# A change to a kernel

A Trainium2 kernel in raw Bass. Each change is traced through the code before it is run; then its result is given, and at the end why.

## The inputs

From the reference program:

~~~python
D_MODEL = 1024
BATCH = 1
SEQ = 512
DEPTH = 1
CHUNK = 64
CONV_WIDTH = 512
CONV_KERNEL = 31
RWKV_WIDTH = 512
RWKV_HEAD = 64
RWKV_HEADS = RWKV_WIDTH // RWKV_HEAD
LORA_W = 64
LORA_A = 64
LORA_G = 128
N_EXPERTS = 64
TOP_K = 8
N_GROUPS = 8
TOPK_GROUPS = 4
D_EXPERT = 256
D_SHARED = 256
ROUTED_SCALE = 2.5
EXPERT_BLOCK = 256
RMS_EPS = 1e-6
LN_EPS = 1e-5
GN_EPS = 64e-5
COL_CONV = 2 * CONV_WIDTH
COL_RWKV = 3 * RWKV_WIDTH + LORA_W + LORA_A + LORA_G
COL_GATE = 2 * D_MODEL
D_IN = COL_CONV + COL_RWKV + COL_GATE
kernel_name = 'hybrid_conv_rwkv7_moe_stream_encoder'
_drawn_inputs = setup_inputs
def setup_inputs(seed: int = 0) -> dict:
    key = jax.random.key(seed)
    keys = jax.random.split(key, 40)
    counter = [0]
    def nk():
        k = keys[counter[0]]
        counter[0] += 1
        return k
    def nrm(shape, scale):
        return jax.random.normal(nk(), shape, jnp.float32) * scale
    def gain(shape):
        return 1.0 + nrm(shape, 0.05)
    L, D, CW, RW = DEPTH, D_MODEL, CONV_WIDTH, RWKV_WIDTH
    return {
        'x': nrm((BATCH, SEQ, D), 1.0),
        'c': nrm((BATCH, D), 1.0),
        'w_ada': nrm((L, D, 6 * D), 0.5 * D ** -0.5),
        'b_ada': nrm((L, 6 * D), 0.02),
        'norm_mix_pre': gain((L, D)),
        'norm_mix_post': gain((L, D)),
        'norm_ffn_pre': gain((L, D)),
        'norm_ffn_post': gain((L, D)),
        'w_in': nrm((L, D, D_IN), D ** -0.5),
        'mu_shift': jax.random.uniform(nk(), (L, COL_RWKV), jnp.float32),
        'conv_w': nrm((L, CONV_KERNEL, CW), CONV_KERNEL ** -0.5),
        'conv_b': nrm((L, CW), 0.02),
        'conv_ln_g': gain((L, CW)),
        'conv_ln_b': nrm((L, CW), 0.02),
        'p_conv': nrm((L, CW, D), CW ** -0.5),
        'w0': nrm((L, RW), 1.0) - 1.5,
        'w2': nrm((L, LORA_W, RW), LORA_W ** -0.5),
        'a0': nrm((L, RW), 0.5),
        'a2': nrm((L, LORA_A, RW), 0.5 * LORA_A ** -0.5),
        'g2': nrm((L, LORA_G, RW), LORA_G ** -0.5),
        'k_k': 0.85 + nrm((L, RW), 0.05),
        'k_a': gain((L, RW)),
        'r_k': nrm((L, RWKV_HEADS, RWKV_HEAD), 0.1),
        'gn_g': gain((L, RW)),
        'gn_b': nrm((L, RW), 0.02),
        'p_rwkv': nrm((L, RW, D), RW ** -0.5),
        'w_o': nrm((L, D, D), D ** -0.5),
        'w_router': nrm((L, D, N_EXPERTS), D ** -0.5),
        'b_router': nrm((L, N_EXPERTS), 0.01),
        'we_gate': nrm((L, N_EXPERTS, D, D_EXPERT), D ** -0.5),
        'we_up': nrm((L, N_EXPERTS, D, D_EXPERT), D ** -0.5),
        'we_down': nrm((L, N_EXPERTS, D_EXPERT, D), D_EXPERT ** -0.5),
        'ws_gate': nrm((L, D, D_SHARED), D ** -0.5),
        'ws_up': nrm((L, D, D_SHARED), D ** -0.5),
        'ws_down': nrm((L, D_SHARED, D), D_SHARED ** -0.5),
    }
def setup_inputs(seed=0):
    import zlib
    import numpy as np
    out = dict(_drawn_inputs(seed))
    spreads = {}
    factors = {'norm_ffn_post': 4.123, 'conv_b': 2.874, 'conv_ln_b': 3.646, 'k_k': 3.247, 'gn_b': 5.184}
    for name, (base, spread) in spreads.items():
        noise = np.random.default_rng([zlib.crc32(name.encode()), seed]).standard_normal(out[name].shape)
        drawn = base * np.exp(spread * noise) if base else spread * noise
        out[name] = __import__('jax').numpy.asarray(drawn.astype(out[name].dtype))
    for name, factor in factors.items():
        out[name] = (out[name] * factor).astype(out[name].dtype)
    return out
~~~

## The kernel

This version passes the check below. Parts that the changes do not touch are left out, as marked.

~~~python
from contextlib import ExitStack
import concourse.bass as bass
from concourse import mybir
F32 = mybir.dt.float32
F32R = mybir.dt.float32r
BF16 = mybir.dt.bfloat16
I32 = mybir.dt.int32
U32 = mybir.dt.uint32
ALU = mybir.AluOpType
ACT = mybir.ActivationFunctionType
AX = mybir.AxisListType
P = 128
D = 1024
S = 512
KD = D // P
NT = S // P
# ... lines 17 to 20 left out
HEADS, HD = 8, 64
# ... lines 22 to 25 left out
NE, NG, PER, TOPK, TOPG = 64, 8, 8, 8, 4
DE = 256
SCALE = 2.5
RMS_EPS, LN_EPS, GN_EPS = 1e-6, 1e-5, 64e-5
DECAY = float(0.6065306597126334)
N = 512
class Link:
    def __init__(self, engine, semaphore):
        self.engine, self.semaphore, self.count = engine, semaphore, 0
    def sign(self, instruction):
        self.count += 1
        instruction.then_inc(self.semaphore, 1)
        return self.count
    def wait(self, count=None):
        self.engine.wait_ge(self.semaphore, self.count if count is None else count)
    def __call__(self, instruction):
        self.sign(instruction)
        self.wait()
class Memory:
    def __init__(self, nc, stack):
        self.nc, self.stack, self.semaphores = nc, stack, []
    def sb(self, name, shape, dtype=F32):
        return self.stack.enter_context(self.nc.sbuf_tensor(name, shape, dtype))
    def bank(self, name, shape=None):
        return self.stack.enter_context(self.nc.psum_tensor(name, shape or [P, N], F32))
    def sem(self, name):
        self.semaphores.append(self.nc.alloc_semaphore(name=name))
        return self.semaphores[-1]
# ... lines 54 to 85 left out
FIRST = 4
DIRECT = 2
# ... lines 88 to 94 left out
def project(nc, w, keep, mix):
    with ExitStack() as stack:
# ... lines 97 to 100 left out
            x = mf.sb("x1", [P, NT, D])
# ... lines 102 to 114 left out
        mean_sq = m.sb("mean_sq", [P, NT])
        rstd = m.sb("rstd1", [P, NT])
        sums = m.sb("sums1", [P, NT])
# ... lines 118 to 126 left out
        s_sq, s_rstd = m.sem("p1_squares"), m.sem("p1_rstd")
# ... lines 128 to 138 left out
        s_v, s_a = m.sem("p1_vector_chain"), m.sem("p1_scalar_chain")
        s_glu = m.sem("p1_glu")
        block = stack.enter_context(nc.Block())
# ... lines 142 to 147 left out
        for _, width in IN_SLICES:
# ... lines 149 to 166 left out
        def _(sp):
            sp.dma_start(crow[:, :], w["c"][0].rearrange("(r n) -> r n", n=P)).then_inc(s_crow, 16)
            sp.dma_start(wide[0:ADA, :], w["b_ada"][0].rearrange("(r n) -> r n", n=N)).then_inc(s_wide, 16)
            for g, name in enumerate(GAINS):
                sp.dma_start(wide[ADA + 2 * g:ADA + 2 * g + 2, :],
                              w[name][0].rearrange("(r n) -> r n", n=N)).then_inc(s_wide, 16)
            sp.dma_start(x[:, :, :], w["x"][0].rearrange("(t p) d -> p t d", p=P)).then_inc(s_x, 16)
            for n, (kind, i) in enumerate(STREAM):
                if n >= RING1:
                    free_wait(sp, STREAM[n - RING1])
                if kind == "ada":
                    at, width, source = i * N, N, w["w_ada"][0]
                else:
                    (at, width), source = IN_SLICES[i], w["w_in"][0]
                sp.dma_start(ring[:, n % RING1, :, 0:width],
                             source[:, at:at + width].rearrange("(k p) n -> p k n", p=P)).then_inc(
                                 s_slot[n % RING1], 16)
        @block.gpsimd
        def _(pool):
            pool.memset(keep.ident[:, :], 0.0).then_inc(s_const, 1)
            pool.memset(keep.ones[:, :], 1.0).then_inc(s_const, 1)
            pool.memset(keep.power[:, :], -0.5).then_inc(s_const, 1)
            pool.memset(upad[:, :, 0:CK - 1], 0.0).then_inc(s_const, 1)
            pool.wait_ge(s_const, 4)
            pool.affine_select(out=keep.ident[:, :], in_=keep.ident[:, :], compare_op=ALU.not_equal, fill=1.0,
                               base=0, pattern=[[-1, P]], channel_multiplier=1).then_inc(s_const, 1)
            pool.wait_ge(s_sq, 1)
            pool.tensor_tensor(rstd[:, :], mean_sq[:, :], keep.power[:, 0:NT], ALU.pow).then_inc(s_rstd, 1)
            for b in range(len(Z_TILES) // 2):
                pool.wait_ge(s_whi, b + 1)
                pool.tensor_tensor(pair(ring_lo, b), pair(ring, b), exact(w_hi[:, b % 2, :, :]), ALU.subtract).then_inc(s_wlo, 1)
        @block.scalar
        def _(act):
# ... lines 200 to 210 left out
            for t in range(NT):
                sq = act.activation(hT[:, 2 * t:2 * t + 2, :], x[:, t, :].rearrange("p (a b) -> p a b", b=S), ACT.Square, accum_out=sums[:, t:t + 1])
# ... lines 213 to 218 left out
            def gain_copy(i):
                if has_gain(i):
                    act.wait_ge(s_gain, gains_to(i) + 1)
                    act.activation(keep.mod[:, i * N:i * N + N], pg[:, :], ACT.Copy).then_inc(s_adag, 1)
            for i in range(FIRST):
                gain_copy(i)
                for k in range(2 * i, 2 * i + 2):
                    act.wait_ge(s_ht, k + 1)
                    act.activation(hT[:, k, :], pt[k % 2][:, :], ACT.Copy).then_inc(s_hA, 1)
            def split(b):
# ... lines 229 to 231 left out
                act.activation(w_hi[:, b % 2, :, :], pair(ring, b), ACT.Copy).then_inc(s_whi, 1)
            split(0)
            act.wait_ge(s_colV, 1)
            for k in range(KD):
                act.activation(h_hi[:, k, :], hT[:, k, :], ACT.Identity, scale=modcol[:, KD + k:KD + k + 1],
                               bias=modcol[:, k:k + 1]).then_inc(s_hhi, 1)
            split(1)
            act.wait_ge(s_vec, 2)
            for n, (s, t) in enumerate(Z_TILES):
# ... lines 241 to 243 left out
                if kind == "rwkv":
                    act.activation(mix.zr[:, i, :], z[:, :], ACT.Copy,
                                   scale=keep.one_minus_mu[:, i:i + 1]).then_inc(s_zA, 1)
                elif kind == "value":
                    act.activation(upad[:, i, CK - 1:], z[:, :], ACT.Copy).then_inc(s_zA, 1)
# ... lines 249 to 261 left out
        def _(pe):
            pe.wait_ge(s_const, 5)
            pe.wait_ge(s_crow, 16)
            pe.transpose(pg[:, 0:KD], crow[:, :], keep.ident[0:KD, 0:KD]).then_inc(s_cT, 1)
# ... lines 266 to 314 left out
            pe.transpose(pt[0][:, P:P + N_TAP], trows[:, :], keep.ident[0:N_TAP, 0:N_TAP]).then_inc(s_vecT, 1)
# ... lines 316 to 321 left out
            for n, (s, t) in enumerate(Z_TILES):
# ... lines 323 to 331 left out
                cs = slice(n % 2 * P, n % 2 * P + P)
# ... lines 333 to 346 left out
        def _(dve):
# ... lines 348 to 351 left out
            for t in range(1, NT, 2):
                nc.vector.tensor_scalar(x[:, t, :], x[:, t, :], rstd[:, t:t + 1], None, ALU.mult).then_inc(s_xV, 1)
            dve.wait_ge(s_silu, 1)
            def ada_partial(i):
# ... lines 356 to 359 left out
                first = DIRECT if i < FIRST else 0
# ... lines 361 to 401 left out
            def conv_taps(first, end):
                for product in range(first, end):
# ... lines 404 to 409 left out
                    else:
                        link.wait(done[r])
# ... lines 412 to 434 left out
def rwkv(nc, w, keep, mix):
    with ExitStack() as stack:
# ... lines 437 to 458 left out
        X, XT = m.sb("X", [P, HEADS, P]), m.sb("XT", [P, HEADS, P])
# ... lines 460 to 465 left out
        bank = [m.bank(f"b{i}") for i in range(8)]
# ... lines 467 to 484 left out
        s_cm, s_cmV, s_cd, s_csq = (m.sem(f"p2_conv_{n}") for n in ("sums", "mean", "centred", "squared"))
# ... lines 486 to 488 left out
        s_v, s_a, s_g = m.sem("p2_vector_chain"), m.sem("p2_scalar_chain"), m.sem("p2_pool_chain")
        s_tokp, s_tok = m.sem("p2_tok_turned"), m.sem("p2_tok_ready")
        s_pair, s_pairV = m.sem("p2_pair_products"), m.sem("p2_pair_masked")
# ... lines 492 to 499 left out
        block = stack.enter_context(nc.Block())
# ... lines 501 to 513 left out
        def _(sp):
            sp.dma_start(loras[0:LORA_W, :], w["w2"][0]).then_inc(s_w, 16)
            sp.dma_start(loras[LORA_W:P, :], w["a2"][0]).then_inc(s_w, 16)
            sp.dma_start(g2[:, :], w["g2"][0]).then_inc(s_w, 16)
        @block.gpsimd
        def _(pool):
# ... lines 520 to 524 left out
            link.wait()
# ... lines 526 to 537 left out
            for c in range(NT):
                for u in range(4):
                    heads, _ = unit(u)
# ... lines 541 to 552 left out
        def _(act):
# ... lines 554 to 556 left out
            for j, (dst, bias) in enumerate(((sg, "w0"), (aB, "a0"), (gate_r, None))):
                for r in range(RT_):
                    act.wait_ge(s_lora, RT_ * j + r + 1)
                    if bias:
                        act.activation(dst[:, r, :], bank[r][:, :], ACT.Sigmoid, bias=vcol(bias, r)).then_inc(s_loraA, 1)
                    else:
                        act.activation(dst[:, r, :], bank[r][:, :], ACT.Copy).then_inc(s_loraA, 1)
                if j == 0:
                    for r in range(RT_):
                        act.wait_ge(s_kk, r + 1)
                        act.activation(bonus[:, r, :], A[:, r, :], ACT.Square).then_inc(s_kksq, 1)
# ... lines 568 to 570 left out
            for r in range(RT_):
                link.wait(r + 1)
                act.activation(bonus[:, r, :], bonus[:, r, :], ACT.Exp, scale=-0.5).then_inc(s_kkroot, 1)
            for r in range(RT_):
                act.wait_ge(s_cc, r + 1)
                if r == 0:
                    act.activation(mid_e[:, :, :], mid[:, :, :], ACT.Exp, scale=-DECAY).then_inc(s_mid, 1)
                act.activation(ep[:, r, :], cum[:, r, :], ACT.Exp, scale=-DECAY).then_inc(s_e1, 1)
                act.activation(sg[:, r, :], sg[:, r, :], ACT.Exp, scale=-DECAY).then_inc(s_e3, 1)
                act.wait_ge(s_e1, r + 1)
                act.activation(cum[:, r, :], cum[:, r, :], ACT.Exp, scale=DECAY).then_inc(s_e2, 1)
            def tokens(c, i):
# ... lines 583 to 585 left out
                act.activation(tok[:, c % 2, i, :], bank[(6, 7, 6)[i]][:, :], ACT.Copy).then_inc(s_tok, 1)
            def conv_root():
                act.wait_ge(s_cvarV, 1)
                count = link.sign(act.activation(conv_stat[:, :], conv_stat[:, :], ACT.Ln))
                link.wait(count)
                act.activation(conv_stat[:, :], conv_stat[:, :], ACT.Exp, scale=-0.5).then_inc(s_croot, 1)
            for i in range(3):
                tokens(0, i)
            for c in range(NT):
                for lv in range(STEPS):
                    for g in range(2):
# ... lines 597 to 600 left out
                        act.activation(Z[:, lv % 2, 4 * g:4 * g + 4, :], bank[g][:, :].rearrange("p (h t) -> p h t", h=4),
                                       ACT.Copy).then_inc(s_zA, 1)
                        if lv == 0 and g == 0:
# ... lines 604 to 608 left out
                            for q in range(2):
                                act.activation(G[:, q, :, :], bank[6 + q][:, 0:RT_ * HD].rearrange("p (r v) -> p r v", r=RT_),
                                               ACT.Copy).then_inc(s_GA, 1)
                    if c == 0 and 1 <= lv <= RT_:
                        act.wait_ge(s_cd, lv)
                        act.activation(conv_tmp[:, lv - 1, :], co[:, lv - 1, :], ACT.Square).then_inc(s_csq, 1)
                    elif c == 2 and lv < RT_:
                        act.wait_ge(s_cn, lv + 1)
                        act.wait_ge(s_cvar, 1)
                        act.activation(conv_tmp[:, lv, :], co[:, lv, :], ACT.Sigmoid, bias=vcol("conv_ln_b", lv),
                                       scale=vcol("conv_ln_g", lv)).then_inc(s_csig, 1)
# ... lines 620 to 623 left out
                for q in range(2):
                    act.activation(zr[HD * q:HD * q + HD, 0:4, c * P:(c + 1) * P],
                                   bank[2 + q][HD * q:HD * q + HD, :].rearrange("p (r t) -> p r t", r=RT_),
                                   ACT.Copy).then_inc(s_YA, 1)
# ... lines 628 to 630 left out
        def _(pe):
# ... lines 632 to 677 left out
            for c in range(NT):
                ts = slice(c * P, (c + 1) * P)
                B_tok, K_tok, V_tok = (tok[:, c % 2, i, :] for i in range(3))
                for u in range(4):
                    _, q = unit(u)
# ... lines 683 to 700 left out
                    mm.then_inc(s_pair, 1)
                for lv in range(STEPS):
                    n = c * STEPS + lv
                    for g in range(2):
# ... lines 705 to 711 left out
                        for h in range(4 * g, 4 * g + 4):
                            cs = slice((h % 4) * P, (h % 4 + 1) * P)
# ... lines 714 to 717 left out
                    for g in range(2):
# ... lines 719 to 724 left out
                        for h in range(4 * g, 4 * g + 4):
                            cs = slice((h % 4) * P, (h % 4 + 1) * P)
# ... lines 727 to 739 left out
                if c < LAST_C:
                    for r in range(RT_):
                        cs = slice(r * P, (r + 1) * P)
# ... lines 743 to 761 left out
        def _(dve):
# ... lines 763 to 788 left out
            for r in range(RT_):
                link.wait(done[r])
                done[r] = link.sign(V.tensor_copy(mid[:, r, :], cum[:, r, P // 2 - 1::P]))
            for r in range(RT_):
                link.wait(done[r])
                chunks = cum[:, r, :].rearrange("p (c t) -> p c t", c=NT)
                done[r] = link.sign(V.tensor_tensor(chunks, chunks, wide(mid[:, r, :].unsqueeze(2), [P, NT, P]), ALU.subtract))
            for r in range(RT_):
                link.wait(done[r])
# ... lines 798 to 805 left out
            for r in range(RT_):
                link.wait(done[r])
# ... lines 808 to 812 left out
            for r in range(RT_):
                link.wait(done[r])
                done[r] = link.sign(V.tensor_tensor(aB[:, r, :], aB[:, r, :], A[:, r, :], ALU.mult))
            for r in range(RT_):
                link.wait(done[r])
                V.scalar_tensor_tensor(out=bonus[:, r, :], in0=k_[:, r, :], scalar=vcol("r_k", r), in1=r_[:, r, :],
                                       op0=ALU.mult, op1=ALU.mult).then_inc(s_rk, 1)
            link.wait()
# ... lines 821 to 830 left out
            link.wait()
# ... lines 832 to 835 left out
            for c in range(NT):
                for u in range(4):
                    heads, q = unit(u)
                    dve.wait_ge(s_pair, 4 * c + u + 1)
# ... lines 840 to 844 left out
                    first = link.sign(V.tensor_tensor(X[:, heads, :], bank[4 + q][:, 0:2 * P].rearrange("p (h t) -> p h t", h=2),
                                                      wide(low1[:, :].unsqueeze(1), [P, 2, P]), ALU.mult))
                    second = link.sign(V.tensor_tensor(XT[:, heads, :], products[:, :, 0:P], wide(masks[:, 0:1, :], [P, 2, P]),
# ... lines 848 to 851 left out
                    link.wait(first)
                    V.tensor_tensor(X[:, heads, :], X[:, heads, :], one, ALU.add).then_inc(s_x2, 1)
                    link.wait(second)
# ... lines 855 to 896 left out
                link.wait()
# ... lines 898 to 903 left out
def merge(nc, w, keep, mix):
    with ExitStack() as stack:
# ... lines 906 to 909 left out
        sq = m.sb("sq3", [P, RT_, S])
        stat = m.sb("stat3", [P, S])
        headones = m.sb("headones3", [P, P])
        sums = m.sb("sums3", [P, 2, NT, 2])
        mean_sq, rstd = m.sb("mean_sq3", [P, 2, NT]), m.sb("rstd3", [P, 2, NT])
        bank = [m.bank(f"c{i}") for i in range(8)]
        co, y, gates, vec = mix.co, mix.zr[:, 0:4, :], mix.gates, keep.vec
        s_pc, s_pr, s_wo, s_x = (m.sem(f"p3_{n}_in") for n in ("p_conv", "p_rwkv", "w_o", "x"))
# ... lines 918 to 920 left out
        s_sq = m.sem("p3_squared")
# ... lines 922 to 924 left out
        s_y = m.sem("p3_rwkv_out")
        s_p = m.sem("p3_projected")
        s_pV = m.sem("p3_projected_taken")
        s_o = m.sem("p3_out_projected")
        s_oA = m.sem("p3_out_squares")
        s_r = m.sem("p3_rstd")
# ... lines 931 to 933 left out
        s_st = m.sem("p3_stored")
        s_v, s_a = m.sem("p3_vector_chain"), m.sem("p3_scalar_chain")
        block = stack.enter_context(nc.Block())
# ... lines 937 to 941 left out
        def _(sp):
            sp.dma_start(p_conv[:, :, :], w["p_conv"][0].rearrange("(k p) n -> p k n", p=P)).then_inc(s_pc, 16)
            sp.dma_start(p_rwkv[:, :, :], w["p_rwkv"][0].rearrange("(k p) n -> p k n", p=P)).then_inc(s_pr, 16)
            sp.dma_start(w_o[:, :, :], w["w_o"][0].rearrange("(k p) n -> p k n", p=P)).then_inc(s_wo, 16)
            sp.dma_start(x[:, :, :], w["x"][0].rearrange("(t p) d -> p t d", p=P)).then_inc(s_x, 16)
            for t in range(NT):
                sp.wait_ge(s_x1, t + 1)
                sp.dma_start(keep.x1_dram[t * P:(t + 1) * P, :], x[:, t, :]).then_inc(s_st, 16)
            for t in range(NT):
                sp.wait_ge(s_h2, t + 1)
                sp.dma_start(keep.h2_dram[t * P:(t + 1) * P, :], h2(t)).then_inc(s_st, 16)
            sp.wait_ge(s_st, 16 * 2 * NT)
        @block.gpsimd
        def _(pool):
            pool.memset(headones[:, :], 0.0).then_inc(s_g, 1)
            for q in range(2):
                pool.wait_ge(s_g, 1 + q)
                pool.memset(headones[HD * q:HD * q + HD, HD * q:HD * q + HD], 1.0).then_inc(s_g, 1)
            pool.wait_ge(s_g, 3)
            for j in range(2 * NT):
                kind, t = j % 2, j // 2
                pool.wait_ge(s_oA, j + 1)
                pool.tensor_tensor(rstd[:, kind, t:t + 1], mean_sq[:, kind, t:t + 1], keep.power[:, 0:1],
                                   ALU.pow).then_inc(s_r, 1)
        @block.scalar
        def _(act):
            link = Link(act, s_a)
            for r in range(RT_):
                act.wait_ge(s_d, r + 1)
                act.activation(sq[:, r, :], y[:, r, :], ACT.Square).then_inc(s_sq, 1)
# ... lines 972 to 975 left out
            for r in range(RT_):
                link.wait(logs[r])
                act.activation(sq[:, r, :], sq[:, r, :], ACT.Exp, scale=-0.5).then_inc(s_root, 1)
            for t in range(NT):
                act.wait_ge(s_o, 2 * t + 2)
                for half in range(2):
                    act.wait_ge(s_y, RT_)
                    if t or half:
                        link.wait()
                    link.sign(act.activation(stat[:, :], bank[(2 * t + half) % 4][:, :], ACT.Square,
                                             accum_out=sums[:, 0, t, half:half + 1]))
                link.wait()
                link(act.activation(mean_sq[:, 0, t:t + 1], sums[:, 0, t, 0:1], ACT.Identity, bias=sums[:, 0, t, 1:2]))
                act.activation(mean_sq[:, 0, t:t + 1], mean_sq[:, 0, t:t + 1], ACT.Copy, scale=1.0 / D,
                               bias=RMS_EPS).then_inc(s_oA, 1)
                act.wait_ge(s_x1, t + 1)
                for half in range(2):
                    link.sign(act.activation(stat[:, :], x[:, t, half * N:half * N + N], ACT.Square,
                                             accum_out=sums[:, 1, t, half:half + 1]))
                    link.wait()
                link(act.activation(mean_sq[:, 1, t:t + 1], sums[:, 1, t, 0:1], ACT.Identity, bias=sums[:, 1, t, 1:2]))
                act.activation(mean_sq[:, 1, t:t + 1], mean_sq[:, 1, t:t + 1], ACT.Copy, scale=1.0 / D,
                               bias=RMS_EPS).then_inc(s_oA, 1)
        @block.tensor
        def _(pe):
# ... lines 1001 to 1003 left out
            def square_sums():
                for r in range(RT_):
                    pe.wait_ge(s_sq, r + 1)
                    pe.matmul(bank[r][:, :], headones[:, :], sq[:, r, :], start=True, stop=True).then_inc(s_var, 1)
            for j, (p_w, src, s_in, s_ready) in enumerate(((p_conv, co, s_pc, None), (p_rwkv, y, s_pr, s_y))):
                pe.wait_ge(s_in, 16)
# ... lines 1010 to 1024 left out
            for t in range(NT):
                for half in range(2):
# ... lines 1027 to 1031 left out
                    mm.then_inc(s_o, 1)
        @block.vector
        def _(dve):
# ... lines 1035 to 1040 left out
            def gate_product(n):
                dve.wait_ge(s_p, n + 1)
                gated = V.tensor_tensor(gates[:, n, :], gates[:, n, :], bank[5 + n % 3][:, :], ALU.mult)
                if n < KD:
                    gated.then_inc(s_pV, 1)
# ... lines 1046 to 1049 left out
            for r in range(RT_):
                dve.wait_ge(s_var, r + 1)
                V.tensor_scalar(sq[:, r, :], bank[r][:, :], HD * GN_EPS, None, ALU.add).then_inc(s_varV, 1)
                if r < 3:
                    gate_product(r)
            for r in range(RT_):
# ... lines 1056 to 1060 left out
                V.tensor_tensor(y[:, r, :], y[:, r, :], mix.gate_r[:, r, :], ALU.mult).then_inc(s_y, 1)
# ... lines 1062 to 1066 left out
            for t in range(NT):
                dve.wait_ge(s_r, 2 * t + 1)
                gt, g2row, shift = keep.mod[:, 2 * D:3 * D], keep.mod[:, 4 * D:5 * D], keep.mod[:, 3 * D:4 * D]
                for half in range(2):
                    cs = slice(half * N, half * N + N)
                    link.sign(V.scalar_tensor_tensor(out=h2(t)[:, cs], in0=bank[(2 * t + half) % 4][:, :],
                                                     scalar=rstd[:, 0, t:t + 1], in1=gt[:, cs], op0=ALU.mult, op1=ALU.mult))
                link.wait()
                V.tensor_tensor(x[:, t, :], x[:, t, :], h2(t), ALU.add).then_inc(s_x1, 1)
                dve.wait_ge(s_r, 2 * t + 2)
# ... lines 1077 to 1081 left out
NO_TOKEN, NO_ROW = 8 * S, 16 * S * TOPK
BIG = 1e30
def route(nc, w, keep, moe):
    with ExitStack() as stack:
        m = Memory(nc, stack)
        spare = [0]
        def old(*shape):
# ... lines 1089 to 1092 left out
            assert spare[0] <= 5 * D
# ... lines 1094 to 1105 left out
        wsd, wr, g8 = old(2, D), old(KD, NE), old(NT, NG, 8)
        scores, biased, sel, gated, left, rank, resets = (old(NT, NE) for _ in range(7))
# ... lines 1108 to 1114 left out
        colf, before = m.sb("colf4", [P, P]), m.sb("before", [P, P])
        cnt, more, ends, done_, part = (old(NE) for _ in range(5))
        bf = m.sb("bf", [P, 4])
        bank = [m.bank(f"d{i}") for i in range(8)]
        s_h, s_wr, s_ws = [m.sem(f"p4_h2_{t}_in") for t in range(NT)], m.sem("p4_router_in"), m.sem("p4_shared_in")
# ... lines 1120 to 1127 left out
        s_v = m.sem("p4_vector_chain")
        block = stack.enter_context(nc.Block())
        @block.sync
        def _(sp):
            for t in range(NT):
                sp.dma_start(h2[:, t, :], keep.h2_dram[t * P:(t + 1) * P, :]).then_inc(s_h[t], 16)
            sp.dma_start(wr[:, :, :], w["w_router"][0].rearrange("(k p) n -> p k n", p=P)).then_inc(s_wr, 16)
            sp.dma_start(br[:, :], w["b_router"][0].rearrange("(a n) -> a n", a=1).to_broadcast([P, NE])).then_inc(s_wr, 16)
            for j, name in enumerate(("ws_gate", "ws_up")):
                sp.dma_start(ws[:, j, :, :], w[name][0].rearrange("(k p) n -> p k n", p=P)).then_inc(s_ws, 16)
            sp.dma_start(wsd[:, :, :], w["ws_down"][0].rearrange("(k p) n -> p k n", p=P)).then_inc(s_ws, 16)
            for b in range(moe.RING):
                moe.load(sp, b, b)
        @block.gpsimd
        def _(pool):
            pool.iota(toki[:, :], [[P, NT]], base=0, channel_multiplier=1).then_inc(s_io, 1)
            pool.iota(pi[:, :], [[0, 1]], base=0, channel_multiplier=1).then_inc(s_io, 1)
            pool.iota(iota_i[:, :], [[1, S]], base=0, channel_multiplier=0).then_inc(s_io, 1)
            pool.memset(resets[:, :, :], 1.0).then_inc(s_io, 1)
            pool.memset(moe.offsets[:, 0:1], float(NO_TOKEN)).then_inc(s_io, 1)
            pool.memset(moe.offsets[:, 1:2], float(NO_ROW)).then_inc(s_io, 1)
            pool.wait_ge(s_io, 6)
            pool.memset(resets[:, :, 0:1], 0.0).then_inc(s_io, 1)
        @block.scalar
        def _(act):
            for t in range(NT):
                act.wait_ge(s_t, 2 * t + 1)
                act.activation(h2T[:, 0:4, t * P:(t + 1) * P], bank[0][:, :].rearrange("p (k s) -> p k s", k=4),
                               ACT.Copy).then_inc(s_tA, 1)
            act.wait_ge(s_lg, 1)
            act.activation(scores[:, :, :], bank[2][:, 0:NT * NE].rearrange("p (t e) -> p t e", t=NT),
                           ACT.Sigmoid).then_inc(s_sc, 1)
            def sigmoid(t):
                act.wait_ge(s_s, t + 1)
                if t >= 2:
                    act.wait_ge(s_sV, t - 1)
                act.activation(sig[:, t % 2, :], bank[4 + t % 2][:, 0:DE], ACT.Sigmoid).then_inc(s_sA, 1)
            sigmoid(0)
            for t in range(NT):
                if t < NT - 1:
                    sigmoid(t + 1)
                act.wait_ge(s_ht, t + 1)
                if t >= 2:
                    act.wait_ge(s_dn, t - 1)
                act.activation(hT[:, t % 2, :, :], bank[3][:, 0:2 * P].rearrange("p (k s) -> p k s", k=2),
                               ACT.Copy).then_inc(s_htA, 1)
                act.wait_ge(s_dn, t + 1)
                for half in range(2):
                    act.activation(moe.shared[:, t, half * N:half * N + N], bank[6 + half][:, :], ACT.Copy).then_inc(s_dnA, 1)
        @block.tensor
        def _(pe):
            for t in range(NT):
                pe.wait_ge(s_h[t], 16)
                for half in range(2):
                    if t:
                        pe.wait_ge((s_tA, s_tV)[half], t)
                    for k in range(4):
                        c0 = (half * 4 + k) * P
                        mm = pe.transpose(bank[half][:, k * P:(k + 1) * P], h2[:, t, c0:c0 + P], keep.ident[:, :])
# ... lines 1187 to 1203 left out
            def shared_down(t):
# ... lines 1205 to 1207 left out
                for k in range(2):
                    mm = pe.transpose(bank[3][:, k * P:(k + 1) * P], gu[:, t % 2, k * P:(k + 1) * P], keep.ident[:, :])
# ... lines 1210 to 1213 left out
                for half in range(2):
                    for k in range(2):
                        mm = pe.matmul(bank[6 + half][:, :], hT[:, t % 2, k, :], wsd[:, k, half * N:half * N + N],
# ... lines 1217 to 1238 left out
            for j in range(2):
                mm = pe.matmul(bank[2][0:1, j * P:(j + 1) * P], bf[:, j:j + 1], keep.ident[:, :], start=True, stop=True)
            mm.then_inc(s_blkp, 1)
        @block.vector
        def _(dve):
            link = Link(dve, s_v)
# ... lines 1245 to 1258 left out
            link.sign(V.tensor_scalar(tokf[:, 2, :], tokf[:, 0, :], float(TOPK), float(-NO_ROW), ALU.mult, ALU.add))
# ... lines 1260 to 1270 left out
            link.wait()
# ... lines 1272 to 1274 left out
            link.wait()
# ... lines 1276 to 1280 left out
            link.wait()
# ... lines 1282 to 1287 left out
            link.wait()
            for t in range(NT):
                link.sign(V.max(top8[:, t, :], biased[:, t, :]))
            link.wait()
# ... lines 1292 to 1294 left out
            link.wait()
            V.tensor_tensor(sel[:, :, :], left[:, :, :], biased[:, :, :], ALU.is_lt).then_inc(s_sel, 1)
            dve.wait_ge(s_sel, 1)
            link(V.tensor_tensor(gated[:, :, :], scores[:, :, :], sel[:, :, :], ALU.mult))
            link(V.tensor_reduce(total[:, :], gated[:, :, :], AX.X, ALU.add))
            hidden(2)
            link(V.reciprocal(over[:, :], total[:, :]))
            for t in range(NT):
                link.sign(V.tensor_scalar(values[:, t * NE:(t + 1) * NE, 0], gated[:, t, :], over[:, t:t + 1], SCALE, ALU.mult, ALU.mult))
# ... lines 1304 to 1309 left out
            link.wait()
            whole, parts = values[:, :, :], moe.parts[:, :, :, :, :].rearrange("p t e v j -> p (t e) v j")
            for j in range(3):
                link(V.tensor_copy(parts[:, :, :, j], whole))
                if j < 2:
                    link(V.tensor_tensor(whole, whole, parts[:, :, :, j], ALU.subtract))
# ... lines 1316 to 1329 left out
            link(V.tensor_reduce(bf[:, 2:3], done_[:, :], AX.X, ALU.add))
            link(V.tensor_reduce(bf[:, 3:4], part[:, :], AX.X, ALU.add))
# ... lines 1332 to 1343 left out
def plan_experts(nc, m, w, keep, moe):
    moe.RING = 4
    moe.ring = m.sb("expert_ring", [P, moe.RING, 3 * KD * DE])
    moe.place = m.sb("place", [P, NT, NE])
    moe.parts = m.sb("table_parts", [P, NT, NE, 3, 3], BF16)
    moe.iota = m.sb("iota", [P, S])
    moe.xg = m.sb("xg", [P, 4, D])
    moe.blocks = m.sb("blocks", [1, 2, P], I32)
    moe.n_blocks = m.sb("n_blocks", [1, 1], I32)
    moe.offsets = m.sb("offsets", [P, 2])
    moe.s_ring = [m.sem(f"expert_slot{i}_in") for i in range(moe.RING)]
    moe.rows = nc.dram_tensor("expert_rows", (S * TOPK, D), F32, kind="Internal").ap()
# ... lines 1356 to 1363 left out
    moe.load = load
def experts(nc, w, keep, moe):
    with ExitStack() as stack:
# ... lines 1367 to 1378 left out
        y = m.sb("y5", [P, 4, D])
# ... lines 1380 to 1382 left out
        py = [m.bank(f"py{i}") for i in range(2)]
# ... lines 1384 to 1387 left out
        s_sum = m.sem("p5_numbers_whole")
# ... lines 1389 to 1395 left out
        s_y, s_yA, s_yV = m.sem("p5_down"), m.sem("p5_y_by_scalar"), m.sem("p5_y_by_vector")
        s_x1 = m.sem("p5_x1_in")
        s_out = [m.sem(f"p5_scattered{i}") for i in range(4)]
        block = stack.enter_context(nc.Block())
        MAIN = NE - 4
        STEPS = (MAXB + 3) // 4 * 4
        def steps(engine, stages, last=None):
            most = max(lead for lead, _ in stages)
# ... lines 1404 to 1433 left out
        @block.sync
        def _(sp):
            with sp.Fori(1, NE // RING) as turn:
                for u in range(RING):
                    sp.wait_ge(s_y, RING * turn + (u - RING + 1))
                    moe.load(sp, RING * turn + u, u)
            count = sp.value_load(moe.n_blocks[0:1, 0:1], min_val=NE, max_val=MAXB)
            with sp.Fori(NE // RING, STEPS // RING) as turn:
                with sp.If(RING * turn < count):
                    for u in range(RING):
                        with sp.If(RING * turn + u < count):
                            sp.wait_ge(s_y, RING * turn + (u - RING + 1))
                            expert = sp.value_load(moe.blocks[0:1, 0, bass.ds(RING * turn + u, 1)], min_val=0, max_val=NE - 1)
                            moe.load(sp, expert, u)
            sp.dma_start(moe.x1[:, :, :], keep.x1_dram.rearrange("(t p) d -> p t d", p=P)).then_inc(s_x1, 16)
            sp.wait_ge(s_x1, 16)
        @block.gpsimd
        def _(pool):
            last_token, last_row = pool.to_reg(S - 1), pool.to_reg(S * TOPK - 1)
            def carry_wait(semaphore, b, place):
                taken(pool, semaphore, b, 1)
                nc.gpsimd.tensor_tensor(carrier[0:1, place:place + 1], moe.offsets[0:1, 0:1], moe.offsets[0:1, 0:1],
                                        ALU.add).then_inc(semaphore, 1)
            def gather(b, u, first):
                pool.wait_ge(s_num, b + 1)
                taken(pool, s_x, b, 4)
                carry_wait(s_gather, b, 0)
                pool.indirect_dma_start(moe.xg[:, u % 4, :], None, keep.h2_dram,
                                        bass.IndirectOffsetOnAxis(tokens[:, u % 4, 0:1], 0),
                                        bounds_check=last_token, oob_is_err=False).then_inc(s_xg[u % 4], 16)
            def scatter(b, u, first):
                pool.wait_ge(s_rows, b + 1)
                pool.wait_ge(s_yA, b + 1)
                pool.wait_ge(s_yV, b + 1)
                carry_wait(s_scatter, b, 1)
                pool.indirect_dma_start(moe.rows, bass.IndirectOffsetOnAxis(row_ids[:, u % 4, 0:1], 0), y[:, u % 4, :], None,
                                        bounds_check=last_row, oob_is_err=False).then_inc(s_out[u % 4], 16)
            steps(pool, [(4, gather), (0, scatter)], lambda b, u: slot_done(pool, s_out, b, u, 16))
        @block.scalar
        def _(act):
            def sigmoid(b, u, first):
                act.wait_ge(s_pg, b + 1)
                taken(act, s_hid, b, 2)
                act.activation(sig[:, u % 2, :], pg[:, :], ACT.Sigmoid).then_inc(s_sig, 1)
            def xT_half(b, u, first):
                act.wait_ge(s_x, b + 1)
                taken(act, s_gu, b, 2)
                act.activation(xT[:, u % 2, 0:4, :], px[0][:, :].rearrange("p (k s) -> p k s", k=4), ACT.Copy).then_inc(s_xA, 1)
            def hiddenT(b, u, first):
                act.wait_ge(s_h, b + 1)
                taken(act, s_y, b, 2)
                act.activation(hT[:, u % 2, :, :], ph[:, 0:2 * P].rearrange("p (k s) -> p k s", k=2), ACT.Copy).then_inc(s_hA, 1)
            def y_half(b, u, first):
                act.wait_ge(s_y, b + 1)
                left(act, b, u)
                act.activation(y[:, u % 4, 0:N], py[0][:, :], ACT.Copy).then_inc(s_yA, 1)
            steps(act, [(1, sigmoid), (0, hiddenT), (2, xT_half), (0, y_half)])
        @block.tensor
        def _(pe):
            def gate_up(j):
                bank, read, done = ((pg, s_t, s_pg), (pu, s_hid, s_gu))[j]
                def code(b, u, first):
# ... lines 1496 to 1505 left out
            def turn_x(b, u, first):
# ... lines 1507 to 1509 left out
                rows = moe.xg[:, u % 4, :].rearrange("p (d k) -> p k d", k=KD)
                for k in range(KD):
                    mm = pe.transpose(px[k // 4][:, (k % 4) * P:(k % 4 + 1) * P], rows[:, k, :], keep.ident[:, :])
                mm.then_inc(s_x, 1)
            def turn_hidden(b, u, first):
                pe.wait_ge(s_hid, b + 1)
                taken(pe, s_hA, b, 1)
                rows = hid[:, u % 2, :].rearrange("p (d k) -> p k d", k=2)
                for k in range(2):
                    mm = pe.transpose(ph[:, k * P:(k + 1) * P], rows[:, k, :], keep.ident[:, :])
                mm.then_inc(s_h, 1)
            def numbers(b, u, first):
# ... lines 1522 to 1526 left out
            def down(b, u, first):
# ... lines 1528 to 1531 left out
                for half in range(2):
                    for k in range(2):
                        mm = pe.matmul(py[half][:, :], hT[:, u % 2, k, :], weights[:, k, half * N:half * N + N],
                                       start=(k == 0), stop=(k == 1))
                mm.then_inc(s_y, 1)
            steps(pe, [(1, gate_up(0)), (0, turn_hidden), (1, gate_up(1)), (2, turn_x), (4, numbers), (0, down)])
        @block.vector
        def _(dve):
            V = nc.vector
            def silu(b, u, first):
# ... lines 1542 to 1544 left out
            def hidden(b, u, first):
# ... lines 1546 to 1549 left out
            def xT_half(b, u, first):
                dve.wait_ge(s_x, b + 1)
                taken(dve, s_gu, b, 2)
                V.tensor_copy(xT[:, u % 2, 4:8, :], px[1][:, :].rearrange("p (k s) -> p k s", k=4)).then_inc(s_xV, 1)
            def numbers(b, u, first):
                dve.wait_ge(s_id, b + 1)
                taken(dve, s_x, b, 4)
                V.tensor_reduce(number[:, u % 4, :], pid[:, 0:9].rearrange("p (v j) -> p v j", j=3), AX.X, ALU.add).then_inc(s_sum, 1)
                dve.wait_ge(s_sum, b + 1)
                V.tensor_tensor(tokens[:, u % 4, :], number[:, u % 4, 1:2], moe.offsets[:, 0:1], ALU.add).then_inc(s_num, 1)
            def row_numbers(b, u, first):
                dve.wait_ge(s_num, b + 1)
                left(dve, b, u)
                V.tensor_tensor(row_ids[:, u % 4, :], number[:, u % 4, 2:3], moe.offsets[:, 1:2], ALU.add).then_inc(s_rows, 1)
            def places(b, u, first):
                expert, start = b, 0
                if not first:
                    expert = dve.value_load(moe.blocks[0:1, 0, bass.ds(b, 1)], min_val=0, max_val=NE - 1)
                    start = dve.value_load(moe.blocks[0:1, 1, bass.ds(b, 1)], min_val=0, max_val=S - P)
                taken(dve, s_id, b, 2)
                V.tensor_copy(place[:, u % 2, :].unsqueeze(2), moe.place[:, :, bass.ds(expert, 1)]).then_inc(s_col, 1)
                V.tensor_copy(column[:, u % 2, :, :].unsqueeze(2),
                              moe.parts[:, :, bass.ds(expert, 1), :, :].rearrange("p t e v j -> p t e (v j)"))
                dve.wait_ge(s_col, b + 1)
                for t in range(NT):
                    last = V.tensor_scalar(hot[:, u % 2, t, :], moe.iota[:, bass.ds(start, P)], place[:, u % 2, t:t + 1], None,
                                           ALU.is_equal)
                last.then_inc(s_hot, 1)
            def y_half(b, u, first):
                dve.wait_ge(s_y, b + 1)
                left(dve, b, u)
                V.tensor_copy(y[:, u % 4, N:2 * N], py[1][:, :]).then_inc(s_yV, 1)
            steps(dve, [(1, silu), (4, places), (1, hidden), (2, xT_half), (4, numbers), (1, row_numbers), (0, y_half)])
# ... lines 1583 to 1643 stand in the diff
    with ExitStack() as stack:
        m = Memory(nc, stack)
        keep = Names()
        keep.mod = m.sb("mod", [P, 6 * D])
        keep.ident = m.sb("ident", [P, P])
        keep.ones = m.sb("ones", [P, P])
        keep.power = m.sb("power", [P, 8])
        keep.vec = m.sb("vec", [P, N_VEC])
        keep.one_minus_mu = m.sb("one_minus_mu", [P, NZ_RWKV])
        keep.silu_c = m.sb("silu_c", [P, KD])
        keep.x1_dram = nc.dram_tensor("x1_rows", (S, D), F32, kind="Internal").ap()
        keep.h2_dram = nc.dram_tensor("h2_rows", (S, D), F32, kind="Internal").ap()
        with ExitStack() as mix_stack:
            mm = Memory(nc, mix_stack)
            mix = Names()
            mix.gates = mm.sb("gates", [P, NZ_GATE, S])
            mix.zr = mm.sb("zr", [P, NZ_RWKV, S])
            mix.co = mm.sb("co", [P, RT_, S])
            mix.taps = mm.sb("taps", [P, N_TAP])
            project(nc, w, keep, mix)
            mix.gate_r = mm.sb("gate_r", [P, RT_, S])
            mix.bonus = mm.sb("bonus", [P, RT_, S])
            rwkv(nc, w, keep, mix)
            merge(nc, w, keep, mix)
        moe = Names()
        moe.shared = m.sb("shared", [P, NT, D])
        moe.x1 = keep.mod[:, 0:4 * D].rearrange("p (t d) -> p t d", t=NT)
        with ExitStack() as moe_stack:
            me = Memory(nc, moe_stack)
            plan_experts(nc, me, w, keep, moe)
            route(nc, w, keep, moe)
            experts(nc, w, keep, moe)
# ... lines 1676 to 1680 left out
def kernel(**inputs):
# ... lines 1682 to 1690 left out
    out = nc.dram_tensor("out_rows", (1, S, D), F32, kind="ExternalOutput").ap()
# ... lines 1692 to 1694 left out
~~~

## The check

Each version is built for the chip and then run in the instruction-level simulator with its race detector on. The run must end, and the outputs must be finite and agree with the reference within bounds. A version can fail by a data race, a semaphore race, a deadlock, NaN or inf, wrong values, a read of memory that it has not written, or a refusal by the build. The simulator fills memory that was never written with NaN and refuses most reads of bytes that still belong to an earlier tile. The race detector takes semaphore waits and drains, with what follows from them, as order. Queue order serves between TensorE's matmuls and transposes, except in the row-tile case below; on another engine it does not order a compute instruction's write after an earlier compute instruction's read, whatever the distance. It also counts as data races, when nothing orders them, two engines on one PSUM bank and 32-partition quadrant, reads included; two matmuls from different row tiles of one tiling mode into one bank and quadrant; and two Pool instructions in which different Q7 cores both read or both write the same 16 partitions, the cores being counted from each operand's start partition. A wait on an engine's compute instruction covers its earlier compute instructions. Most reads of SBUF or PSUM bytes last written under another tensor's name are refused, padding included.

## Change 1, to the kernel above

~~~diff
--- before.py
+++ after.py
@@ -1583,61 +1583,111 @@
 def combine(nc, w, keep, moe, out):
     with ExitStack() as stack:
         m = Memory(nc, stack)
-        rows = m.sb("rows6", [P, 4, TOPK, N])
+        H = TOPK // 2
+        rows = m.sb("rows6", [P, NT, TOPK, D])
         x1 = moe.x1
-        y = m.sb("y6", [P, 2, D])
-        sq = m.sb("sq6", [P, D])
-        sums, mean_sq, rstd = m.sb("sums6", [P, NT]), m.sb("mean_sq6", [P, NT]), m.sb("rstd6", [P, NT])
-        s_red, s_y, s_sq, s_r, s_o, s_st = (m.sem(f"p6_{n}") for n in ("reduced", "y", "squares", "rstd", "out", "stored"))
-        s_v, s_a = m.sem("p6_vector_chain"), m.sem("p6_scalar_chain")
-        s_in = [m.sem(f"p6_rows{i}_in") for i in range(4)]
+        y = m.sb("y6", [P, NT, D])
+        sq = m.sb("sq6", [P, 2, N])
+        first, second = m.sb("first_half6", [P, NT, 2]), m.sb("second_half6", [P, NT])
+        whole, rstd = m.sb("whole6", [P, NT]), m.sb("rstd6", [P, NT])
+        bank = [m.bank(f"e{i}") for i in range(2 * NT)]
+        s_pe_in = [m.sem(f"p6_tensor_rows{t}_in") for t in range(NT)]
+        s_dve_in = [m.sem(f"p6_vector_rows{t}_in") for t in range(NT)]
+        s_sum = m.sem("p6_tensor_sum")
+        s_pair, s_tree = m.sem("p6_pairs"), m.sem("p6_tree")
+        s_y, s_gt = m.sem("p6_y"), m.sem("p6_y_gated")
+        s_half, s_whole, s_r = m.sem("p6_half_squares"), m.sem("p6_squares"), m.sem("p6_rstd")
+        s_o, s_st = m.sem("p6_out"), m.sem("p6_stored")
+        s_a = m.sem("p6_scalar_chain")
         block = stack.enter_context(nc.Block())
         expert_rows = moe.rows.rearrange("(t p j) d -> t p j d", p=P, j=TOPK)
+        LAST = NT - 1
+        def cols(half):
+            return slice(half * N, half * N + N)
         @block.sync
         def _(sp):
-            for n in range(2 * NT):
-                t, half = n // 2, n % 2
-                if n >= 4:
-                    sp.wait_ge(s_red, n - 3)
-                sp.dma_start(rows[:, n % 4, :, :], expert_rows[t][:, :, half * N:half * N + N]).then_inc(s_in[n % 4], 16)
-            for t in range(NT):
-                sp.wait_ge(s_o, t + 1)
-                sp.dma_start(out[0, t * P:(t + 1) * P, :], x1[:, t, :]).then_inc(s_st, 16)
-            sp.wait_ge(s_st, 16 * NT)
+            for t in range(LAST):
+                sp.dma_start(rows[:, t, 0:H, :], expert_rows[t][:, 0:H, :]).then_inc(s_pe_in[t], 16)
+                sp.dma_start(rows[:, t, H:TOPK, :], expert_rows[t][:, H:TOPK, :]).then_inc(s_dve_in[t], 16)
+            for half in range(2):
+                sp.dma_start(rows[:, LAST, 0:H, cols(half)], expert_rows[LAST][:, 0:H, cols(half)]).then_inc(s_pe_in[LAST], 16)
+                sp.dma_start(rows[:, LAST, H:TOPK, cols(half)],
+                             expert_rows[LAST][:, H:TOPK, cols(half)]).then_inc(s_dve_in[LAST], 16)
+            for t in range(NT):
+                for half in range(2):
+                    sp.wait_ge(s_o, 2 * t + half + 1)
+                    sp.dma_start(out[0, t * P:(t + 1) * P, cols(half)], x1[:, t, cols(half)]).then_inc(s_st, 16)
+            sp.wait_ge(s_st, 16 * 2 * NT)
+        @block.tensor
+        def _(pe):
+            for t in range(NT):
+                for half in range(2):
+                    pe.matmul(bank[2 * t + half][:, :], keep.ident[:, :], moe.shared[:, t, cols(half)], start=True, stop=False)
+                    pe.wait_ge(s_pe_in[t], 16 * (half + 1) if t == LAST else 16)
+                    for j in range(H):
+                        mm = pe.matmul(bank[2 * t + half][:, :], keep.ident[:, :], rows[:, t, j, cols(half)],
+                                       start=False, stop=(j == H - 1))
+                    mm.then_inc(s_sum, 1)
         @block.gpsimd
         def _(pool):
             for t in range(NT):
-                pool.wait_ge(s_sq, t + 1)
-                pool.tensor_tensor(rstd[:, t:t + 1], mean_sq[:, t:t + 1], keep.power[:, 0:1], ALU.pow).then_inc(s_r, 1)
+                pool.wait_ge(s_whole, t + 1)
+                pool.tensor_tensor(rstd[:, t:t + 1], whole[:, t:t + 1], keep.power[:, 0:1], ALU.pow).then_inc(s_r, 1)
         @block.scalar
         def _(act):
             link = Link(act, s_a)
             for t in range(NT):
-                act.wait_ge(s_y, t + 1)
-                link(act.activation(sq[:, :], y[:, t % 2, :], ACT.Square, accum_out=sums[:, t:t + 1]))
-                act.activation(mean_sq[:, t:t + 1], sums[:, t:t + 1], ACT.Copy, scale=1.0 / D, bias=RMS_EPS).then_inc(s_sq, 1)
+                act.wait_ge(s_y, 2 * t + 1)
+                if t:
+                    link.wait()
+                act.activation(sq[:, 0, :], y[:, t, cols(0)], ACT.Square, accum_out=first[:, t, 0:1]).then_inc(s_half, 1)
+                act.wait_ge(s_half, t + 1)
+                link.sign(act.activation(first[:, t, 1:2], first[:, t, 0:1], ACT.Copy, bias=D * RMS_EPS))
+                act.wait_ge(s_y, 2 * t + 2)
+                link(act.activation(sq[:, 1, :], y[:, t, cols(1)], ACT.Square, accum_out=second[:, t:t + 1]))
+                act.activation(whole[:, t:t + 1], second[:, t:t + 1], ACT.Identity, bias=first[:, t, 1:2]).then_inc(s_whole, 1)
         @block.vector
         def _(dve):
-            link = Link(dve, s_v)
             V = nc.vector
             gt = keep.mod[:, 5 * D:6 * D]
+            trees = [0, 0]
+            def tree(t, cs):
+                V.tensor_tensor(rows[:, t, H:H + 2, cs], rows[:, t, H:H + 2, cs], rows[:, t, H + 2:TOPK, cs],
+                                ALU.add).then_inc(s_pair, 1)
+                trees[0] += 1
+                dve.wait_ge(s_pair, trees[0])
+                V.tensor_tensor(rows[:, t, H, cs], rows[:, t, H, cs], rows[:, t, H + 1, cs], ALU.add).then_inc(s_tree, 1)
+                trees[1] += 1
+            def add(t, half):
+                dve.wait_ge(s_tree, trees[1])
+                dve.wait_ge(s_sum, 2 * t + half + 1)
+                V.tensor_tensor(y[:, t, cols(half)], rows[:, t, H, cols(half)], bank[2 * t + half][:, :], ALU.add).then_inc(s_y, 1)
+            def gated(t, half):
+                dve.wait_ge(s_y, 2 * t + half + 1)
+                dve.wait_ge((s_half, s_whole)[half], t + 1)
+                V.scalar_tensor_tensor(out=y[:, t, cols(half)], in0=y[:, t, cols(half)], scalar=D ** 0.5, in1=gt[:, cols(half)],
+                                       op0=ALU.mult, op1=ALU.mult).then_inc(s_gt, 1)
             def finish(t):
                 dve.wait_ge(s_r, t + 1)
-                link(V.scalar_tensor_tensor(out=y[:, t % 2, :], in0=y[:, t % 2, :], scalar=rstd[:, t:t + 1], in1=gt,
-                                            op0=ALU.mult, op1=ALU.mult))
-                V.tensor_tensor(x1[:, t, :], x1[:, t, :], y[:, t % 2, :], ALU.add).then_inc(s_o, 1)
-            for t in range(NT):
-                if t >= 2:
-                    dve.wait_ge(s_o, t - 1)
-                for n in (2 * t, 2 * t + 1):
-                    dve.wait_ge(s_in[n % 4], 16 * (n // 4 + 1))
-                    V.tensor_reduce(y[:, t % 2, n % 2 * N:(n % 2 + 1) * N], rows[:, n % 4, :, :].rearrange("p j d -> p d j"),
-                                    AX.X, ALU.add).then_inc(s_red, 1)
-                dve.wait_ge(s_red, 2 * t + 2)
-                V.tensor_tensor(y[:, t % 2, :], y[:, t % 2, :], moe.shared[:, t, :], ALU.add).then_inc(s_y, 1)
-                if t:
-                    finish(t - 1)
-            finish(NT - 1)
+                for half in range(2):
+                    dve.wait_ge(s_gt, 2 * t + half + 1)
+                    V.scalar_tensor_tensor(out=x1[:, t, cols(half)], in0=y[:, t, cols(half)], scalar=rstd[:, t:t + 1],
+                                           in1=x1[:, t, cols(half)], op0=ALU.mult, op1=ALU.add).then_inc(s_o, 1)
+            for t in range(LAST):
+                dve.wait_ge(s_dve_in[t], 16)
+                tree(t, slice(0, D))
+                for half in range(2):
+                    add(t, half)
+                for half in range(2):
+                    gated(t, half)
+                finish(t)
+            for half in range(2):
+                dve.wait_ge(s_dve_in[LAST], 16 * (half + 1))
+                tree(LAST, cols(half))
+                add(LAST, half)
+            for half in range(2):
+                gated(LAST, half)
+            finish(LAST)
 class Names:
     pass
 def layer(nc, w, out):
~~~

### Trace

1. The diff is one hunk that rewrites `combine`.
- Buffers: `rows` grows to `[P, NT, TOPK, D]`, `y` to `[P, NT, D]`, and `sq` becomes `[P, 2, N]`. `first`, `second` and `whole` are new, as are eight PSUM banks `e0`..`e7`.
- Semaphores: new are `s_pe_in[0..3]`, `s_dve_in[0..3]`, `s_sum`, `s_pair`, `s_tree`, `s_gt`, `s_half` and `s_whole`. `s_red`, `s_sq`, `s_v` and `s_in` go.
- SP: two loads per tile, four for `LAST = 3`, then eight half stores.
- PE (new): identity matmuls sum `moe.shared` and rows 0..3 into `bank[2 * t + half]`.
- Pool: `rstd` now comes from `whole`.
- ACT: squares are taken by halves.
- DVE: `tree`, `add`, `gated` and `finish`.

2. Does SBUF hold it? Bytes per partition:
- `rows` 4·8·1024·4 = 131072, `y` 16384, `sq` 4096, small tiles under 200.
- Printed in `layer`: `mod` 24576, `ident` 512, `ones` 512, `shared` 16384, plus small vectors.
- The total is about 193,700 bytes, or 189 KiB.

The Trainium skill, SBUF — State Buffer, gives about 208 KiB usable on trn2, so roughly 19 KiB is spare. This holds only if `moe_stack` is closed, because `expert_ring` alone is 4·6144·4 = 98304 bytes. The call of `combine` is in lines left out. The eight banks also need the earlier phases' banks released, which their own `ExitStack` does.

3. SP loads for t = 0, 1, 2. Each `s_pe_in[t]` and `s_dve_in[t]` takes exactly one DMA of 16. PE waits with `pe.wait_ge(s_pe_in[t], ... 16)` and DVE with `dve.wait_ge(s_dve_in[t], 16)`. Only that one DMA can meet each wait. Every tile has its own slot in `rows`, so the removed `sp.wait_ge(s_red, n - 3)` is no longer needed to protect a slot.

4. SP loads for t = 3. `for half in range(2):` issues four DMAs with no wait between them:
- A0: rows 0:4, columns 0:512, `then_inc(s_pe_in[LAST], 16)`
- B0: rows 4:8, columns 0:512, `s_dve_in[LAST]`
- A1: rows 0:4, columns 512:1024, `s_pe_in[LAST]`
- B1: rows 4:8, columns 512:1024, `s_dve_in[LAST]`

PE at t = 3, half 0 waits for `16 * (half + 1)` = 16 on `s_pe_in[3]`. Is that 16 A0's? A0 and A1 are in flight together and both add to the semaphore. The Trainium skill, DMA: Bandwidth & Descriptors, states that each participating DMA engine posts its own +1 and that completion is not FIFO per issuing engine. It also states that a partial wait on a semaphore shared by two in-flight DMAs can pass on the later DMA's early completions. So 16 can be made up of, say, 10 from A0 and 6 from A1.

No SP wait separates A0 from A1. In the old code `s_in[n % 4]` was reused only after `sp.wait_ge(s_red, n - 3)`, which followed the consumer's wait on the first 16, and that ordering is gone. The wait for 16 can be met by different increments, which is a semaphore race.

5. The same pattern appears on DVE. `dve.wait_ge(s_dve_in[LAST], 16 * (half + 1))` at half 0 waits for 16 with B0 and B1 both outstanding. `tree(LAST, cols(0))` then reads rows 4:8, columns 0:512, which may not have landed. The waits for 32 at half 1 are full counts and are sound. `s_st` is waited only at its total, 16·8 = 128.

6. PE groups. Each bank gets `start=True` on the `shared` matmul, then four accumulating matmuls of N = 512 fp32, which is one bank. Operands are fp32 SBUF, and `keep.ident` is written in `project`. `moe.shared` is written by ACT in `route` under the same name. `s_sum` reaches 2t + half + 1 on the last matmul of each group, and matmuls complete in order. `add` waits on that value before it reads the bank, and PE never returns to that bank. PSUM is not in conflict.

7. DVE chain at t = 0.
- `tree` writes rows 4:6 from rows 4:6 and 6:8, and `s_pair` = 1 is waited.
- The second add writes row 4, setting `s_tree` = 1.
- `add` waits on `s_tree` ≥ 1 and `s_sum` ≥ 1, then 2, with one PSUM input each. `s_y` becomes 1, then 2.

At t = 3 `trees` runs to 4 and then 5, matching the increments. The two halves touch disjoint columns, and PE reads only rows 0:4.

8. Does `gated` overwrite `y` under ACT's read? For half 0, `dve.wait_ge(s_half, t + 1)` follows the Square of `y[:, t, cols(0)]`. For half 1, `s_whole` ≥ t + 1 comes from an ACT instruction after the second Square, which covers it. `finish` waits on `s_r` ≥ t + 1 and `s_gt` ≥ 2t + half + 1 before it writes `x1`. SP stores each half after `s_o` ≥ 2t + half + 1. These accesses are ordered.

9. ACT chain.
- t = 0: Square into `sq[:, 0]` sets `s_half` = 1, which is waited. The Copy signs `s_a` = 1. The second Square signs 2 and waits for 2, covering both `first[:, 0, 1]` and `second`.
- t = 1: `link.wait()` waits for 2 before `sq[:, 0]` is rewritten. The wait on `s_half` ≥ 2 is on a later ACT instruction than the previous write of `sq[:, 1]`, which orders that rewrite.
- Pool waits on `s_whole` ≥ t + 1 before reading `whole`.

10. Is there a cycle? ACT needs `s_y` 2t + 1 and 2t + 2, and both `add` calls come before any `gated`. Pool needs ACT only, and PE needs DMAs only. SP issues all loads before its first wait. Nothing waits for ever.

11. Values. `whole` = Σy² + D·eps, so `rstd` = (D·(mean + eps))^-0.5. `gated` multiplies by `D ** 0.5` = 32 and by `gt`, so the product equals the old y·rstd·gt, which is then added to `x1`. The sum covers `shared`, rows 0..3 on PE and rows 4..7 on DVE, so all eight rows are included.

12. Weighing. Space appears to fit on the printed lines, the arithmetic matches, and there is no deadlock. The fault lies in steps 4 and 5: two unordered DMAs share `s_pe_in[3]` and two share `s_dve_in[3]`, each with a wait at the partial count 16. Any stale read of `rows[:, 3]` would follow from that wait and comes after it. The forecast is a failure by semaphore race at the half-0 wait of the last tile.

Verdict before the run: it fails with a semaphore race (chance of passing: 8 in 100).

### Result

The version failed with a semaphore race.

~~~text
SemaphoreRace: PE (I-7989) waits for semaphore $222 p6_tensor_rows3_in >= 16, which can be met by SP (I-7928) (incremented it to 16) and also by SP (I-7930) (incremented it to 32): on hardware the wait may pass after either.
~~~

## Trying a fix

Step 4 found this fault: I-7928 and I-7930 are its A0 and A1, the two loads of the last tile on `p6_tensor_rows3_in`, and PE's half-0 wait for 16 fits either. Step 5's `s_dve_in[LAST]` is the same slip. Each half needs its own semaphore, which keeps the split loads.

~~~diff
--- before.py
+++ after.py
@@ -1592,6 +1592,6 @@
         whole, rstd = m.sb("whole6", [P, NT]), m.sb("rstd6", [P, NT])
         bank = [m.bank(f"e{i}") for i in range(2 * NT)]
-        s_pe_in = [m.sem(f"p6_tensor_rows{t}_in") for t in range(NT)]
-        s_dve_in = [m.sem(f"p6_vector_rows{t}_in") for t in range(NT)]
+        s_pe_in = [m.sem(f"p6_tensor_rows{i}_in") for i in range(NT + 1)]
+        s_dve_in = [m.sem(f"p6_vector_rows{i}_in") for i in range(NT + 1)]
         s_sum = m.sem("p6_tensor_sum")
         s_pair, s_tree = m.sem("p6_pairs"), m.sem("p6_tree")
@@ -1611,7 +1611,7 @@
                 sp.dma_start(rows[:, t, H:TOPK, :], expert_rows[t][:, H:TOPK, :]).then_inc(s_dve_in[t], 16)
             for half in range(2):
-                sp.dma_start(rows[:, LAST, 0:H, cols(half)], expert_rows[LAST][:, 0:H, cols(half)]).then_inc(s_pe_in[LAST], 16)
+                sp.dma_start(rows[:, LAST, 0:H, cols(half)], expert_rows[LAST][:, 0:H, cols(half)]).then_inc(s_pe_in[LAST + half], 16)
                 sp.dma_start(rows[:, LAST, H:TOPK, cols(half)],
-                             expert_rows[LAST][:, H:TOPK, cols(half)]).then_inc(s_dve_in[LAST], 16)
+                             expert_rows[LAST][:, H:TOPK, cols(half)]).then_inc(s_dve_in[LAST + half], 16)
             for t in range(NT):
                 for half in range(2):
@@ -1624,5 +1624,5 @@
                 for half in range(2):
                     pe.matmul(bank[2 * t + half][:, :], keep.ident[:, :], moe.shared[:, t, cols(half)], start=True, stop=False)
-                    pe.wait_ge(s_pe_in[t], 16 * (half + 1) if t == LAST else 16)
+                    pe.wait_ge(s_pe_in[t + half if t == LAST else t], 16)
                     for j in range(H):
                         mm = pe.matmul(bank[2 * t + half][:, :], keep.ident[:, :], rows[:, t, j, cols(half)],
@@ -1683,5 +1683,5 @@
                 finish(t)
             for half in range(2):
-                dve.wait_ge(s_dve_in[LAST], 16 * (half + 1))
+                dve.wait_ge(s_dve_in[LAST + half], 16)
                 tree(LAST, cols(half))
                 add(LAST, half)
~~~

Each load semaphore now receives one DMA of 16 and every wait on it asks for 16, so only that load can meet it. Half 0 uses index 3 and half 1 index 4, on both sides. The patch adds two semaphores; the message shows number 222, and the 256 of the chip likely leave room. A second fault could have been hidden by this early stop, but steps 6 to 11 found the other orderings and the values sound. Chance of passing: 88 in 100.

The patched version passed the check.

The run confirms that splitting the last tile's load semaphores by half cures the reported race; it was not run on a chip. The patch mends both pairs at once, so no run tested the `s_dve_in` hunks alone. It adds no wait and gives up neither the split loads nor their overlap, at the cost of two more semaphores. The likely room for them, left open in the forecast, was there.

## Why change 1 failed

The rule that decides the case comes from the Trainium skill, DMA: Bandwidth & Descriptors: when two DMAs in flight share a semaphore, a wait for less than their total can pass on increments of the later one, so each in-flight slot gets its own semaphore. Before the change `s_in[n % 4]` was reused too, but `sp.wait_ge(s_red, n - 3)` held the second load until the first was consumed. A chip is exposed too: that page records stale data on trn2 from this pattern, so PE could sum rows that have not landed (not run).

The trace in hindsight. Step 4 decided it. Step 5's second fault, on `s_dve_in[3]`, is not reported by the message; the patched version does not have it, since it waits on `s_dve_in[LAST + half]`. Step 2 rested on left-out lines for the release of `moe_stack` before `combine`; the run reaching the simulator settles that the build found room in SBUF and PSUM.

To carry over. When a load is split into several DMAs so that a consumer can start on the first piece, check that each wait below the semaphore's total can be met by one set of whole DMAs only: either each in-flight DMA has its own semaphore, or the DMAs that the wait does not count are issued only after the consumer's wait has passed or after a wait for the counted DMAs to complete. A wait for the total of all DMAs on the semaphore is safe as it stands.
